# Two-layer trunk of gated linear recurrence, attention and convolutional feed-forward blocks

A Trainium2 kernel in Tile, and a series of changes to it. Each change is traced through the code, then its result is given.

Every product in `project` runs on TensorE as three passes, because each fp32 operand is divided, as in `Weights.get` and `split`, into a rounded high part and a low remainder. SBUF working space is 45 double-width places handed out by `Memory`, first freed first reused, each with its own tag and one slot. Three more places receive raw weights by DMA, and eight PSUM banks rotate through `bank`, `gbank` and `fresh_bank`. `Norm` gathers the sum `S` and the sum of squares `Q` chunk by chunk and half by half, centring on a mean of the early chunks, mostly before the tail chunks arrive. The framework orders conflicting reads and writes of a tile, and `kept` additionally stamps issue-order tokens so that the norm's instructions keep their code order on each engine.

## The inputs

The reference program's inputs, by name, type and shape:

~~~text
x: float32 [1, 512, 1024]
meta: float32 [16, 1024]
a_w_in: float32 [1, 1024, 3072]
a_conv_w: float32 [1, 4, 1536]
a_conv_b: float32 [1, 1536]
a_w_r: float32 [1, 16, 96, 96]
a_b_r: float32 [1, 1536]
a_w_i: float32 [1, 16, 96, 96]
a_b_i: float32 [1, 1536]
a_lambda: float32 [1, 1536]
a_w_out: float32 [1, 1536, 1024]
kv_w: float32 [1024, 2064]
kv_f_b: float32 [16]
b_w_in: float32 [1, 1024, 2048]
b_w_out: float32 [1, 1024, 1024]
f_w_in: float32 [2, 1024, 5632]
f_conv_w: float32 [2, 3, 5632]
f_conv_b: float32 [2, 5632]
f_w_out: float32 [2, 2816, 1024]
ln1_g: float32 [2, 1024]
ln1_b: float32 [2, 1024]
ln2_g: float32 [2, 1024]
ln2_b: float32 [2, 1024]
~~~

## The kernel

This version passes the check below. Parts that the changes do not touch are left out, as marked.

~~~python
import math
from contextlib import ExitStack
import concourse.bass as bass
import concourse.tile as tile
from concourse import mybir
from concourse._compat import with_exitstack
F32 = mybir.dt.float32
F32R = mybir.dt.float32r
AF = mybir.ActivationFunctionType
ALU = mybir.AluOpType
AX = mybir.AxisListType
D, SEQ, META = 1024, 512, 16
T = SEQ + META
RNN, FF, HEADS, HD = 1536, 2816, 16, 64
KD, KR, KF = D // 128, RNN // 128, FF // 128
ALPHA = 4.0 ** 0.25
EPS = 1e-5
PAD = 4
SLOT = PAD + T
NG, NL = 45, 3
AHEAD, EARLY, URGENT = 50, 200, 200
BEFORE = "g0 g0 g1 g1"
SUMMED = "p1 p1"
STARTED = "v1 p1 p1"
PLAN = [
    "- v1 v1 v1", "v1 p2 p2 p2", "g2 p2 g2 -", "p3 p3 p3 p3", "- g3 g3 p4", "p4 g4 p4 p4", "v2 v2 v2 v2", "v2 g4 p5 p5",
    "p5 p5 g5 g5", "p6 p6 p6 p6", "v3 v3 v3 v3+p7", "v3 g6 p7 p7", "p7 - g6 g7", "g7 e e e", "e e e e", "- e e e"]
LRU_W = 960
LRU_AT = {"00": 0, "11": 128, "22": 256, "2": 384, "1": 416, "mid": 544, "12": 672, "10": 704, "mid lo": 832}
ORDER = "R3 R4 R5 S0 L0 R6 S1 R7 R8 L1 R9 S2 R10 R11 L2 G0 S3 G1 L3 G2 F0 F1 F2 G3 F3 " \
    "G4 F4 G5 F5 G6 F6 G7 G8 G9 F7 F8 F9 G10 F10 G11 F11"
P_ACW, P_ACB, P_BR, P_BI, P_LAM = 0, 48, 60, 72, 84
P_FC = 96
P_LN = P_FC + 2 * 4 * 44
NPRM = P_LN + 2 * 4 * 8
class Slot:
    def __init__(self, ap):
        self.f, self.r = ap.bitcast(F32), ap.bitcast(F32R)
class Memory:
    def __init__(self, pool, n, name):
        self.pool, self.idle, self.count, self.name = pool, list(range(n)), 0, name
    def take(self, dtype):
        p = Place()
        p.owner, p.i = self, self.idle.pop(0)
        self.count += 1
        p.ap = self.pool.tile([128, 2 * SLOT], dtype, tag=f"{self.name}{p.i}", bufs=1, name=f"{self.name}_{self.count}")
        p.slots = [Slot(p.ap[:, :SLOT]), Slot(p.ap[:, SLOT:])]
        return p
class Place:
    def __getitem__(self, j):
        return self.slots[j]
    def free(self):
        self.owner.idle.append(self.i)
@with_exitstack
def trunk(ctx: ExitStack, tc: tile.TileContext, d, out):
    nc = tc.nc
    const = ctx.enter_context(tc.tile_pool(name="const", bufs=1))
    psum = ctx.enter_context(tc.tile_pool(name="psum", bufs=1, space=bass.MemoryType.PSUM))
    mem, loads = Memory(const, NG, "g"), Memory(const, NL, "l")
    turn, reserved = [0], set()
    def fresh_bank(i):
        return psum.tile([128, 512], F32, tag=f"b{i}", bufs=1, name="bank")
    def bank():
        while turn[0] % 8 in reserved:
            turn[0] += 1
        turn[0] += 1
        return fresh_bank((turn[0] - 1) % 8)
    prm = const.tile([128, NPRM], F32, name="prm")
    cst = const.tile([128, 272], F32, name="cst")
    small = const.tile([128, 176], F32, name="small")
    ones = const.tile([128, 128], F32, name="ones")
    fb = const.tile([128, HEADS], F32, name="fb")
    ident, tri = cst[:, 0:128], cst[:, 128:256]
    eps = small[:, 36:37]
    def col(i):
        return prm[:, i:i + 1]
    line, late = [None], [None]
    def kept(x, engine):
        if line[0]:
            tc.stamp_issue_order_token(x.ins, line[0] + engine)
        return x
    def tt(eng, o, a, b, op):
        return kept(eng.tensor_tensor(o, a, b, op=op), "v" if eng is nc.vector else "p")
    def stt(o, a, s, b, op0, op1):
        return kept(nc.vector.scalar_tensor_tensor(o, in0=a, scalar=s, in1=b, op0=op0, op1=op1), "v")
    def act(o, i, f, order=None, **k):
        x = nc.scalar.activation(o, i, f, **k)
        if order:
            tc.stamp_issue_order_token(x.ins, order)
            return x
        return kept(x, "a")
    def in_line(f):
        def run(*a, **k):
            line[0] = "norm"
            x = f(*a, **k)
            line[0] = None
            return x
        return run
    class Weights:
        def __init__(self, ap, per=8, width=128, pool=None, pool_step=1, soon=AHEAD):
            self.ap, self.per, self.width, self.pool, self.pool_step, self.soon = ap, per, width, pool, pool_step, soon
            self.live = {}
        def lows(self, n):
            by_pool = self.pool is not None and n >= self.pool and (n - self.pool) % self.pool_step == 0
            return nc.gpsimd if by_pool else nc.vector
        def get(self, i, engine=None):
            n = i // self.per
            if n not in self.live:
                w = self.per * self.width
                raw, hi, lo = loads.take(F32), mem.take(F32R), mem.take(F32R)
                with tc.high_priority(EARLY):
                    nc.sync.dma_start(raw.ap[:, :w], self.ap[n])
                with tc.high_priority(self.soon):
                    line[0] = late[0]
                    kept(nc.scalar.copy(hi.ap[:, :w], raw.ap[:, :w]), "a")
                    tt(engine or self.lows(n), lo.ap[:, :w], raw.ap[:, :w], hi.ap[:, :w].bitcast(F32), ALU.subtract)
                    line[0] = None
                raw.free()
                self.live[n] = hi, lo
            hi, lo = self.live[n]
            s = slice((i % self.per) * self.width, (i % self.per + 1) * self.width)
            return hi.ap[:, s], lo.ap[:, s]
        def ahead(self, n):
            for i in range(n):
                self.get(i * self.per)
        def drop(self, upto):
            for n in sorted(self.live):
                if (n + 1) * self.per <= upto:
                    for p in self.live.pop(n):
                        p.free()
    def mm(ps, w, x, first, last):
        nc.tensor.matmul(ps, lhsT=w, rhs=x, start=first, stop=last)
    def turned(ps, x):
        nc.tensor.transpose(ps, x, ident[:x.shape[0], :x.shape[0]])
    def project(ps, W, base, xs, cols, n=None, k0=0, between={}):
        n = n or len(xs)
        for k, x in enumerate(xs, k0):
            if k in between:
                between[k]()
            wh, wl = W.get(base + k)
            xh, xl = x[0].r[:, cols], x[1].r[:, cols]
            mm(ps, wh, xh, k == 0, False)
            mm(ps, wh, xl, False, False)
            mm(ps, wl, xh, False, k == n - 1)
    def project_all(units, xs, between={}):
        n = len(xs)
        for k, x in enumerate(xs):
            if k in between:
                between[k]()
            for ps, W, base, cols in units:
                project(ps, W, base, [x], cols, n, k)
    def split(p, src, cols, rows=slice(0, 128), func=AF.Copy, **k):
        act(p[0].r[rows, cols], src, AF.Copy)
        tt(nc.vector, p[1].r[rows, cols], src, p[0].f[rows, cols], ALU.subtract)
    def split_half(p, src, cols):
        act(p[0].r[:, cols], src, AF.Copy, scale=0.5)
        stt(p[1].r[:, cols], src, 0.5, p[0].f[:, cols], ALU.mult, ALU.subtract)
    def tok(a, n):
        return slice(PAD + a, PAD + a + n)
    A = slice(PAD, SLOT)
    nc.vector.memset(ones, 1.0 / D)
    nc.vector.memset(eps, EPS)
    act(small[:, 37:38], eps, AF.Sigmoid)
    warm = fresh_bank(7)
    for _ in range(11):
        nc.tensor.matmul(warm[:, 0:128], lhsT=ones, rhs=ones, start=True, stop=True)
    xs, x32 = [], [mem.take(F32) for _ in range(KD // 2)]
    W_rec0, W_rec = Weights(d["w_rec0"], per=3, pool=4), Weights(d["w_rec"], pool=1, pool_step=2)
    for k in range(KD):
        p = mem.take(F32R)
        for s in (p[0], p[1]):
            nc.gpsimd.memset(s.f[:, :PAD], 0.0)
        xs.append(p)
    for k in range(KD):
        w = x32[k // 2][k % 2].f[:, A]
        with tc.high_priority(EARLY):
            nc.sync.dma_start(w, d["x"][k])
        W_rec0.get(3 * k)
        with tc.high_priority(AHEAD):
            split(xs[k], w, A)
        if k == 3:
            nc.sync.dma_start(prm, d["prm"])
    def log1p_series(o, e, t1, t2):
        nc.vector.tensor_scalar(t1, e, 2.0, None, op0=ALU.add)
        nc.vector.reciprocal(t2, t1)
        tt(nc.vector, t1, e, t2, ALU.mult)
        tt(nc.vector, t2, t1, t1, ALU.mult)
        nc.vector.tensor_scalar(o, t2, 1.0 / 15.0, None, op0=ALU.mult)
        for n in (13, 11, 9, 7, 5, 3):
            stt(o, o, 1.0 / n, t2, ALU.add, ALU.mult)
        stt(o, o, 1.0, t1, ALU.add, ALU.mult)
        nc.vector.tensor_scalar(o, o, 2.0, None, op0=ALU.mult)
    m8, p4 = small[:, 0:12], small[:, 12:24]
    def decay_rates():
        lam = prm[:, P_LAM:P_LAM + KR]
        w0, w1, w2, w3 = (small[:, 40 + 12 * i:52 + 12 * i] for i in range(4))
        act(w0, lam, AF.Abs)
        act(w0, w0, AF.Exp, scale=-1.0)
        log1p_series(w3, w0, w1, w2)
        nc.vector.tensor_scalar(w1, lam, -1.0, 0.0, op0=ALU.mult, op1=ALU.max)
        tt(nc.vector, w1, w1, w3, ALU.add)
        nc.vector.tensor_scalar(m8, w1, -8.0, None, op0=ALU.mult)
        nc.vector.tensor_scalar(p4, w1, 4.0, None, op0=ALU.mult)
        nc.sync.dma_start(cst, d["cst"])
        nc.sync.dma_start(fb, d["fb"])
    class Norm:
        open = rest = None
        short = False
        def __init__(self, old, old32, halves, layer, which, tail, keep=True):
            self.old, self.old32, self.halves, self.tail, self.keep = old, old32, halves, tail, keep
            self.base = P_LN + (layer * 4 + which * 2) * 8
            self.rp, self.banks, self.script = None, {}, "fff|fm|f|f|f|fsss|fsss|fsssssssss".split("|")
        def r(self, m, c):
            return self.rp[m // 2][m % 2].f[:, c]
        def add(self, m, h, ps, first, final):
            t0, n = self.halves[h]
            c = tok(t0, n)
            if self.rp is None:
                self.rp = self.old32 or [mem.take(F32) for _ in range(KD // 2)]
            r = self.r(m, c)
            early = KD - self.tail
            if final and m >= early:
                in_line(self.late)(m, h, c, ps[:, :n])
                return
            if first and self.old32:
                stt(r, self.old32[m // 2][m % 2].f[:, c], ALPHA, ps[:, :n], ALU.mult, ALU.add)
            elif first:
                hi, lo = self.old[m].slots
                stt(r, lo.f[:, c], ALPHA, ps[:, :n], ALU.mult, ALU.add)
                stt(r, hi.f[:, c], ALPHA, r, ALU.mult, ALU.add)
            else:
                tt(nc.vector, r, r, ps[:, :n], ALU.add)
            if not final:
                return
            if m == 0 and h == 0:
                self.S, self.Q, self.X = mem.take(F32), mem.take(F32), mem.take(F32)
            S, s = self.S[0].f[:, c], self.S[1].f[:, c]
            if m == 1:
                tt(nc.gpsimd, S, self.r(0, c), r, ALU.add)
            elif 1 < m < early:
                tt(nc.vector if m == early - 1 else nc.gpsimd, S, S, r, ALU.add)
        def begin_all(self, m):
            if self.rp is None:
                self.rp = [mem.take(F32) for _ in range(KD // 2)]
            for t0, n in self.halves:
                c = tok(t0, n)
                r = self.r(m, c)
                hi, lo = self.old[m].slots
                nc.gpsimd.tensor_tensor(r, hi.f[:, c], lo.f[:, c], op=ALU.add)
                nc.gpsimd.tensor_scalar(r, r, ALPHA, 0.0, op0=ALU.mult, op1=ALU.add)
        def sum(self, m, h, ps):
            t0, n = self.halves[h]
            r = self.r(m, tok(t0, n))
            tt(nc.vector, r, r, ps[:, :n], ALU.add)
        def late(self, m, h, c, ps):
            r, S = self.r(m, c), self.S[0].f[:, c]
            tt(nc.vector, r, r, ps, ALU.add)
            tt(nc.vector, S, S, r, ALU.add)
            self.square(m, h, c)
        def center(self, h, first):
            for _ in self.centred(h, first):
                pass
        def centred(self, h, first=False):
            whole = self.short and h == 1
            t0, n = self.halves[h]
            c = tok(t0, n)
            early = KD - self.tail
            S, s = self.S[0].f[:, c], self.S[1].f[:, c]
            @in_line
            def begin():
                mean = bank()[:, :n]
                mm(mean, ones, S, True, True)
                act(s, mean, AF.Copy, scale=KD / early)
                stt(S, s, -float(early), S, ALU.mult, ALU.add)
            @in_line
            def one(k):
                r = self.r(k, c)
                if k < early or not first:
                    tt(nc.vector, r, r, s, ALU.subtract)
                elif self.old32:
                    stt(r, self.old32[k // 2][k % 2].f[:, c], ALPHA, s, ALU.mult, ALU.subtract)
                else:
                    hi, lo = self.old[k].slots
                    stt(r, lo.f[:, c], ALPHA, s, ALU.mult, ALU.subtract)
                    stt(r, hi.f[:, c], ALPHA, r, ALU.mult, ALU.add)
                if k < early or whole:
                    if k >= early:
                        tt(nc.vector, S, S, r, ALU.add)
                    self.square(k, h, c, whole)
            begin()
            yield
            for k in range(KD):
                one(k)
                yield
            in_line(act)(small[:, 38:39], self.X[1].f[:, c.start:c.start + 1], AF.Sqrt)
        def square(self, m, h, c, whole=False):
            r, q = self.r(m, c), self.Q[0].f[:, c]
            e = nc.vector if m >= KD - self.tail and not whole else nc.gpsimd
            if m == 0:
                act(q, r, AF.Square)
            else:
                x = (self.X[0], self.X[1], self.Q[1])[m % 3].f[:, c]
                act(x, r, AF.Square)
                tt(e, q, q, x, ALU.add)
        def places(self, h):
            n = self.halves[h][1]
            blocks = -(-n // 128)
            w = -(-n // blocks // 32) * 32
            return w, [min(i * w, n - w) for i in range(blocks)]
        def its_bank(self, i, h):
            if h == 0 and i not in self.banks:
                b = bank()
                self.banks[i] = (turn[0] - 1) % 8
                return b
            return fresh_bank(self.banks[i])
        @in_line
        def measure(self, h):
            t0 = self.halves[h][0]
            w, at = self.places(h)
            B = len(at)
            self.shift = self.its_bank(0, h)
            ps = self.shift[:, 496:]
            for q, src in enumerate((self.S[0], self.Q[0])):
                for i, o in enumerate(at):
                    mm(ps[:w, 4 * q + i:4 * q + i + 1], src.f[:, PAD + t0 + o:PAD + t0 + o + w], ones[:, 0:1], True, True)
            few = small[:, 144 + 16 * h:160 + 16 * h]
            sh, v = few[:w, 0:B], few[:w, 4:4 + B]
            kept(nc.vector.tensor_copy(sh, ps[:w, 0:B]), "v")
            tt(nc.vector, v, sh, sh, ALU.mult)
            tt(nc.vector, v, ps[:w, 4:4 + B], v, ALU.subtract)
            act(v, v, AF.Sqrt, bias=eps[:w])
            self.v = v
        def spread(self, h, new):
            chunk = in_line(self.chunk)
            yield in_line(self.begin)(h)
            for m in range(KD):
                yield chunk(h, m, new)
            yield in_line(self.lows)()
        def begin(self, h):
            t0, n = self.halves[h]
            c = tok(t0, n)
            w, at = self.places(h)
            kept(nc.vector.reciprocal(self.v, self.v), "v")
            few = small[:, 144 + 16 * h:160 + 16 * h]
            self.rstd = self.its_bank(1, h)
            for o, x in ((self.shift, few[:w, 0:4]), (self.rstd, few[:w, 4:8])):
                for i, a in enumerate(at):
                    mm(o[:, a:a + w], x[:, i:i + 1].broadcast_to([w, 128]), ident[:w, :w], True, True)
            s = self.S[1].f[:, c]
            act(s, self.shift[:, :n], AF.Copy)
            act(self.Q[0].f[:, c], self.rstd[:, :n], AF.Copy)
            for m in range(KD):
                r = self.r(m, c)
                if m < 3:
                    tt(nc.vector, r, r, self.shift[:, :n], ALU.subtract)
                else:
                    tt(nc.gpsimd, r, r, s, ALU.subtract)
        def chunk(self, h, m, new):
            t0, n = self.halves[h]
            c = tok(t0, n)
            r = self.r(m, c)
            g, b = col(self.base + m), col(self.base + 8 + m)
            stt(r, r, g, self.rstd[:, :n] if m < 2 else self.Q[0].f[:, c], ALU.mult, ALU.mult)
            p = new[m]
            act(p[0].r[:, c], r, AF.Identity, bias=b)
            self.lows()
            self.open = p[1].r[:, c], r, b, p[0].f[:, c], ALU.add, ALU.subtract
        def lows(self):
            if self.open:
                stt(*self.open)
            self.open = None
        def residual(self):
            for h, (t0, n) in enumerate(self.halves):
                for m in range(KD):
                    r = self.r(m, tok(t0, n))
                    nc.gpsimd.tensor_scalar(r, r, 1.0, col(self.base + 8 + m), op0=ALU.mult, op1=ALU.add)
        def fresh(self):
            new = []
            for m in range(KD):
                p = mem.take(F32R)
                for s in p.slots:
                    nc.gpsimd.memset(s.f[:, :PAD], 0.0)
                new.append(p)
            return new
        def close(self):
            keep = self.keep
            if keep:
                self.residual()
            for p in ([] if keep else self.rp) + [self.S, self.Q, self.X]:
                p.free()
            return self.rp if keep else None
    class LastNorm(Norm):
        def sums(self, h, parts, first, last):
            t0, n = self.halves[h]
            w, at = self.places(h)
            if first:
                self.stat, self.shift = [bank() for _ in range(2)], bank()
            for ps, x in zip(self.stat, parts):
                for i, o in enumerate(at):
                    start, stop = first and (last or i == 0), last and (first or i == len(at) - 1)
                    mm(ps[:w, i:i + 1], x.f[:, PAD + t0 + o:PAD + t0 + o + w], ones[:, 0:1], start, stop)
            mm(self.shift[:, :n], ones, parts[0].f[:, tok(t0, n)], first, last)
        @in_line
        def measure(self, h, parts=None):
            t0, n = self.halves[h]
            w, at = self.places(h)
            B = len(at)
            self.sums(h, parts or (self.S[0], self.Q[0]), not parts, True)
            few = small[:, 144 + 16 * h:160 + 16 * h]
            sh, v = few[:w, 0:B], few[:w, 4:4 + B]
            kept(nc.vector.tensor_copy(sh, self.stat[0][:w, 0:B]), "v")
            tt(nc.vector, v, sh, sh, ALU.mult)
            tt(nc.vector, v, self.stat[1][:w, 0:B], v, ALU.subtract)
            act(v, v, AF.Sqrt, bias=eps[:w])
            act(self.S[1].f[:, tok(t0, n)], self.shift[:, :n], AF.Copy)
            self.v = v
        def begin(self, h):
            t0, n = self.halves[h]
            c = tok(t0, n)
            w, at = self.places(h)
            kept(nc.vector.reciprocal(self.v, self.v), "v")
            self.rstd = bank()
            for i, a in enumerate(at):
                mm(self.rstd[:, a:a + w], self.v[:, i:i + 1].broadcast_to([w, 128]), ident[:w, :w], True, True)
            for m in range(KD):
                r = self.r(m, c)
                if m < 3:
                    tt(nc.vector, r, r, self.shift[:, :n], ALU.subtract)
                else:
                    tt(nc.gpsimd, r, r, self.S[1].f[:, c], ALU.subtract)
# ... lines 431 to 442 left out
    def out_products(W, base, ins, norm, m, h, held={}, between={}, get=bank):
        K = len(ins)
        t0, n = norm.halves[h]
        if (m, h) in held:
            ps, k, b = held[m, h]
            reserved.remove(b)
        else:
            ps, k = get(), 0
        project(ps[:, :n], W, base + m * K, ins[k:], tok(t0, n), K, k, between)
        if h == 1:
            W.drop(base + (m + 1) * K)
        return ps
    def out_unit(W, base, ins, norm, m, h, first, final, held={}, between={}, get=bank):
        norm.add(m, h, out_products(W, base, ins, norm, m, h, held, between, get), first, final)
    def out_hold(W, base, ins, K, norm, m, h):
        t0, w = norm.halves[h]
        ps = bank()
        reserved.add((turn[0] - 1) % 8)
        project(ps[:, :w], W, base + m * K, ins, tok(t0, w), K)
        return ps, len(ins), (turn[0] - 1) % 8
    def out_last(W, base, ins, norm, first, following, held={}):
        cut = KD - norm.tail
        for m in range(cut):
            for h in range(2):
                out_unit(W, base, ins, norm, m, h, first, True, held)
        for V, n in following:
            V.ahead(n)
        norm.center(0, first)
        K = len(ins)
        for m in range(cut, KD):
            with tc.high_priority(URGENT):
                out_unit(W, base, ins, norm, m, 0, first, True, held)
            if m == cut:
                norm.center(1, first)
        norm.new = new = norm.fresh()
        norm.steps = [norm.spread(i, new) for i in range(2)]
        def step(n):
            for _ in range(n):
                next(norm.steps[0])
        hooks = {cut: {K - 1: lambda: norm.measure(0)}, cut + 1: {3: lambda: step(1), K - 1: lambda: step(2)}}
        for m in range(cut, KD):
            with tc.high_priority(URGENT):
                out_unit(W, base, ins, norm, m, 1, first, True, {}, hooks.get(m, {}))
                if m > cut and m < KD - 1:
                    step(1)
        for p in ins + (norm.old if first and not norm.old32 else []):
            p.free()
        return new
    def out_short(parts, norm, following, held):
        cut, norm.short = KD - norm.tail, True
        def ahead(i):
            late[0] = "norm"
            following.get(i * KD, nc.gpsimd if i == 3 else nc.vector)
            late[0] = None
        for m in range(cut):
            for h in range(2):
                out_unit(*parts[m], norm, m, h, False, True, held)
        waiting = {}
        with tc.high_priority(URGENT):
            for m in range(cut, KD):
                waiting[m] = out_products(*parts[m], norm, m, 0, held)
                if m == cut:
                    norm.center(0, False)
            norm.banks = {0: 2, 1: 3}
            reserved.update(norm.banks.values())
            for m in waiting:
                norm.add(m, 0, waiting[m], False, True)
        norm.new = norm.fresh()
        norm.steps = [norm.spread(i, norm.new) for i in range(2)]
        hooks = {1: lambda: norm.measure(0), 5: lambda: next(norm.steps[0])}
        early = {KD - 2: (0, 1, 3), KD - 1: (2,)}
        for m in range(cut, KD):
            with tc.high_priority(URGENT):
                W, base, ins = parts[m]
                ps = out_products(W, base, ins, norm, m, 1, {}, hooks if m == KD - 1 else {})
                in_line(norm.sum)(m, 1, ps)
            for i in early.get(m, ()):
                ahead(i)
        reserved.clear()
        turn[0] = 4
        norm.rest = norm.centred(1)
        norm.script = "cfcfcfcc|c|f|f|fcfc|c|fmsfsf|fssssssss".split("|")
        for p in parts[KD - 1][2]:
            p.free()
        return norm.new
    def out_end(W, base, ins, norm, held):
        cut = KD - norm.tail
        last = KD - 1
        norm.steps = [norm.spread(i, None) for i in range(2)]
        with tc.high_priority(URGENT):
            for h in range(2):
                for m in range(KD):
                    between = {}
                    if h and m == last:
                        between[len(ins) - 1] = lambda: norm.sums(1, (norm.S[0], norm.Q[0]), True, False)
                    ps = out_products(W, base, ins, norm, m, h, held, between)
                    if m == cut:
                        norm.center(h, False)
                    if h and m == last:
                        in_line(norm.sum)(m, h, ps)
                    else:
                        norm.add(m, h, ps, False, True)
                    if h and m == 0:
                        norm.measure(0)
                    elif h:
                        next(norm.steps[0], None)
                        next(norm.steps[0], None)
            x = (norm.X[0], norm.X[1], norm.Q[1])[last % 3]
            c = tok(*norm.halves[1])
            in_line(act)(x.f[:, c], norm.r(last, c), AF.Square)
            norm.measure(1, (norm.rp[last // 2][last % 2], x))
            for _ in norm.steps[1]:
                pass
    def rest(norm):
        first, second = norm.steps
        moves = {"f": lambda: next(first, None), "s": lambda: next(second, None),
                 "m": lambda: norm.measure(1), "c": lambda: next(norm.rest, None)}
        def before(k):
            late[0] = "norm"
            with tc.high_priority(URGENT):
                for move in norm.script[k]:
                    moves[move]()
        return {k: lambda k=k: before(k) for k in range(KD)}
    HALVES = [(0, 272), (272, 256)]
    NEED = [(14, 258), (272, 256)]
    used = {}
    def gbank(first, n):
        used[first] = used.get(first, -1) + 1
        return fresh_bank(first + used[first] % n)
    W_lru, W_gate = Weights(d["w_lru"], per=1, width=LRU_W, pool=0), Weights(d["w_gate"], soon=20)
    xc, ax, stacks = [], [], {}
    def stack(g):
        x0, x1, x2 = xc[3 * g:3 * g + 3]
        p, e = mem.take(F32R), mem.take(F32R)
        first, second, ends = p[0], p[1], e[0]
        f0, f1, f2 = (ax[3 * g + i][1].f for i in range(3))
        stacks[g] = p, e
        def high(o, to, x, of):
            nc.gpsimd.tensor_scalar(o.r[to, A], x[of, A], 1.0, 0.0, op0=ALU.mult, op1=ALU.add)
        def low(o, to, p, x, of):
            tt(nc.vector, o.r[to, A], x[of, A], p[0].f[of, A], ALU.subtract)
        r = [slice(32 * i, 32 * i + 32) for i in range(4)]
        top, bottom = slice(0, 64), slice(64, 128)
        high(ends, r[3], f0, r[3])
        low(ends, r[2], x0, f0, r[3])
        high(first, top, f1, top)
        low(first, bottom, x1, f1, top)
        high(second, bottom, f1, bottom)
        low(second, top, x1, f1, bottom)
        high(ends, r[0], f2, r[0])
        low(ends, r[1], x2, f2, r[0])
    def recurrent_first():
        first = {}
        for k in range(KD):
            for m in range(3):
                for t0, n in HALVES:
                    if k == 0:
                        first[m, t0] = fresh_bank(len(first))
                    project(first[m, t0][:, :n + 4], W_rec0, 3 * k + m - k, xs[k:k + 1], slice(t0, t0 + n + 4), KD, k)
        W_rec0.drop(3 * KD)
        for m in range(3):
            recurrent_in(m, first)
    def recurrent_in(m, first=None):
        q = mem.take(F32)
        x = q[1]
        p = mem.take(F32R)
        for t0, n in HALVES:
            if first:
# ... lines 611 to 623 left out
    def lru(g):
        gates = []
        for mc in range(3):
            m = 3 * g + mc
            ri = mem.take(F32)
            for gate, bias in ((0, P_BR), (1, P_BI)):
                wh, wl = W_lru.get(2 * g + gate)
                p, e = stacks[g]
                x, x1 = xc[3 * g + mc], xc[3 * g + 1]
                parts = {0: [(wh, "1", p[0]), (wl, "10", x1[0])], 1: [(wh, "mid", e[0]), (wl, "mid lo", e[0])],
                         2: [(wh, "2", p[1]), (wl, "12", x1[0])]}[mc]
                parts = [(wh, str(11 * mc).zfill(2), x[0]), (wh, str(11 * mc).zfill(2), x[1]), (wl, str(11 * mc).zfill(2), x[0])] + parts
                for t0, n in HALVES:
                    ps = gbank(4, 4)
                    c = tok(t0, n)
                    for i, (w, name, y) in enumerate(parts):
                        o = LRU_AT[name]
                        mm(ps[:, :n], w[:, o:o + 128], y.r[:, c], i == 0, i == len(parts) - 1)
                    act(ri[gate].f[:, c], ps[:, :n], AF.Sigmoid, bias=col(bias + m), order="lru")
            gates.append(ri)
        W_lru.drop(2 * g + 2)
        for p in stacks.pop(g):
            p.free()
        for mc in range(3):
            m = 3 * g + mc
            r = gates[mc][0].f[:, A]
            act(ax[m][0].f[:, A], r, AF.Exp, scale=m8[:, m:m + 1], order="lru")
            act(r, r, AF.Tanh, scale=p4[:, m:m + 1], order="lru")
        for mc in range(3):
            r = gates[mc][0].f[:, A]
            act(r, r, AF.Sqrt, order="lru")
        for mc in range(3):
            m = 3 * g + mc
            r, i = (s.f[:, A] for s in gates[mc].slots)
            a, x = (s.f[:, A] for s in ax[m].slots)
            stt(r, a, 1.0, r, ALU.add, ALU.mult)
            tt(nc.gpsimd, i, i, x, ALU.mult)
            tt(nc.vector, r, r, i, ALU.mult)
            nc.vector.tensor_tensor_scan(x, a, r, initial=0.0, op0=ALU.mult, op1=ALU.add)
            gates[mc].free()
            xc[m].free()
    ps_in = []
    def gate_project(m):
        q = ax[m]
        for t0, n in HALVES:
            ps = gbank(0, 4)
            c = tok(t0, n)
            project(ps[:, :n], W_gate, m * KD, xs, c)
            if m < KR - 3:
                act(q[0].f[:, c], ps[:, :n], AF.Copy)
            else:
                act(q[0].f[:, c], ps[:, :n], AF.Gelu_apprx_tanh, order="lru")
        W_gate.drop((m + 1) * KD)
    def gate_finish(m):
        q, p = ax[m], mem.take(F32R)
        if m < KR - 3:
            act(q[0].f[:, A], q[0].f[:, A], AF.Gelu_apprx_tanh, order="lru")
        tt(nc.vector, q[1].f[:, A], q[0].f[:, A], q[1].f[:, A], ALU.mult)
        split(p, q[1].f[:, A], A)
        q.free()
        ps_in.append(p)
    steps = {"R": recurrent_in, "S": stack, "L": lru, "G": gate_project, "F": gate_finish}
    recurrent_first()
    decay_rates()
    for step in ORDER.split():
        steps[step[0]](int(step[1:]))
    for p in xs:
        p.free()
    W_fin = [Weights(d[f"w_fin{i}"]) for i in range(2)]
    W_aout, norm = Weights(d["w_aout"]), Norm(None, x32, HALVES, 0, 0, 2)
    held = {(0, i): out_hold(W_aout, 0, ps_in[:-1], KR, norm, 0, i) for i in range(2)}
    h = out_last(W_aout, 0, ps_in, norm, True, [(W_fin[0], 4)], held)
    def conv_ffn(layer, before, halves, norm, following):
        h, h32 = before.new, before.rp
        norm.old32 = h32
        W, V = W_fin[layer], Weights(d[f"w_fout{layer}"])
        base = P_FC + layer * 4 * 44
        cols = slice(PAD + halves[0][0], PAD + halves[1][0] + halves[1][1])
        gs, ts = [], {}
        def conv(m, v, half, ps):
            t0, n = halves[half]
            i = base + 22 * v + m
            x = ts[m][v].f[:, tok(t0, n)]
            act(x, ps[:, 2:n + 2], AF.Identity, scale=col(i + 88), bias=col(i + 132))
            stt(x, ps[:, 1:n + 1], col(i + 44), x, ALU.mult, ALU.add)
            stt(x, ps[:, 0:n], col(i), x, ALU.mult, ALU.add)
            if half == 1:
                W.drop((2 * m + v + 1) * KD)
        def part(m, v, half):
            t0, n = halves[half]
            ps = bank()
            return ps[:, :n + 2], W, (2 * m + v) * KD, slice(PAD + t0 - 2, PAD + t0 + n)
        def first_chunks():
            mv = [(m, v) for m in range(2) for v in range(2)]
            for half in range(2):
                units = [part(m, v, half) for m, v in mv]
                project_all(units, h, {} if half else rest(before))
                if half == 0:
                    for m in range(2):
                        ts[m] = mem.take(F32)
                for (m, v), u in zip(mv, units):
                    conv(m, v, half, u[0])
            before.close()
        def gated(m):
            t = ts[m]
            a, b = t[0].f[:, cols], t[1].f[:, cols]
            act(a, a, AF.Gelu_apprx_tanh)
            tt(nc.vector, b, a, b, ALU.mult)
            p = mem.take(F32R)
            split(p, b, cols)
            t.free()
            gs.append(p)
# ... lines 736 to 767 left out
    R = slice(0, HEADS)
# ... lines 769 to 776 left out
    def forget():
        act(e, z, AF.Abs)
        act(e, e, AF.Exp, scale=-1.0)
        log1p_series(lg, e, t1, t2)
        stt(z, z, 0.0, lg, ALU.min, ALU.subtract)
        hi, lo = lf.ap[:, 0:80], lf.ap[:, 80:160]
        act(hi, z, AF.Copy)
        tt(nc.vector, lo, z, hi.bitcast(F32), ALU.subtract)
    def forget_sums():
        for t0, n in HALVES:
# ... lines 787 to 795 left out
            C = [cs[0].r[32 * i:32 * i + HEADS, c] for i in range(4)]
# ... lines 797 to 802 left out
    sg, sg0 = [], const.tile([128, 8, 2], F32, name="sg0")
# ... lines 804 to 818 left out
    VT = [(0, 16)] + [(16 + 128 * i, 128) for i in range(4)]
    V = {}
    def value_weights(quarter, k):
        return W_v.get((quarter - 1) * KD + k) if quarter else W_v0.get(k)
# ... lines 823 to 837 left out
    def value_place(quarter, ti, ps):
        w = 256 if quarter else 256 + HEADS
        return ps[:VT[ti][1] if ti else 48, :w]
# ... lines 841 to 869 left out
    def value_unit(quarter, ti):
        ps = value_place(quarter, ti, gbank(0, 2))
        for k in range(KD):
            value_part(quarter, ti, ps, k)
        value_done(quarter, ti, ps)
    nc.gpsimd.memset(xm.bitcast(F32), 0.0)
    QB, KB = [[mem.take(F32R) for _ in range(2)] for _ in range(2)]
    PM, MP = mem.take(F32R), mem.take(F32R)
# ... lines 878 to 888 left out
    def pair_unit(j, which, half, ps=None):
# ... lines 890 to 894 left out
        W = W_q if which else W_k
# ... lines 896 to 918 left out
    def pair_start(j):
        bias_rows(j)
        pair_unit(j, 0, 0)
    def bias_rows(j):
        for hp in range(2):
            r, o = 2 * j + hp, 64 - 64 * hp
            nc.sync.dma_start(QB[j % 2][hp].f[o + 2:o + 4, :T], cs[0].f[r:r + 33:32, A])
            nc.sync.dma_start(KB[j % 2][hp].f[o:o + 2, :T], cs[0].f[64 + r:97 + r:32, A])
    m0 = const.tile([2, HEADS, META], F32, name="m0")
    st0 = const.tile([2, 3, HEADS], F32, name="st0")
    heads = {}
    def scores(i):
        j, hp = i // 2, i % 2
        ka, qa, kb, qb = pairs[j][0], pairs[j][1], KB[j % 2], QB[j % 2]
        XY = mem.take(F32)
        Z = heads[i - 1][2] if hp else mem.take(F32)
        X, Y, Z0 = XY[0], XY[1], Z[hp]
        P = [None, X.f[:, 0:144], X.f[:, 144:416], Y.f[:, 0:400], Z0.f[:, 0:528]]
# ... lines 937 to 976 left out
    def weigh_early(i):
        P = heads[i][0]
# ... lines 979 to 990 left out
    def weigh_meta(i):
        P, pm = heads[i][0], PM[i % 2]
        bm = gbank(5, 3)
        for ti in range(1, 5):
            turned(bm[0:16, (ti - 1) * 128:ti * 128], P[ti][:, 0:16])
        act(pm.r[0:16, 0:512], bm[0:16, :], AF.Copy)
        act(pm.r[64:80, 0:512], bm[0:16, :], AF.Copy)
        tt(nc.vector, pm.r[32:48, 0:512], bm[0:16, :], pm.f[0:16, 0:512], ALU.subtract)
    def weigh_late(i):
        P, E3 = heads[i][0], heads[i][5][i % 2]
        b3 = gbank(5, 3)
        for ti in range(3, 5):
            turned(b3[:, (ti - 3) * 128:(ti - 2) * 128], P[ti][:, 272:400])
        act(E3.r[:, 0:256], b3[:, :256], AF.Copy)
        tt(nc.vector, E3.r[:, 256:512], b3[:, :256], E3.f[:, 0:256], ALU.subtract)
        heads[i][1].free()
        if i % 2:
            heads[i][2].free()
# ... lines 1009 to 1051 left out
    def meta_weigh(heads):
        ps = gbank(5, 3)
        for i in heads:
            turned(ps[0:16, 2 * i:2 * i + 2], m0[:, i, :])
        pm, c = MP[0], slice(2 * heads[0], 2 * heads[-1] + 2)
        act(pm.r[0:16, c], ps[0:16, c], AF.Copy)
        act(pm.r[64:80, c], ps[0:16, c], AF.Copy)
        tt(nc.vector, pm.r[32:48, c], ps[0:16, c], pm.f[0:16, c], ALU.subtract)
    def meta_mix(heads):
        ps = gbank(5, 3)
        for i in heads:
            j = i // 2
            mm(ps[:, 2 * i:2 * i + 2], V[0, j // 4][0].r[0:80, (j % 4) * 128:(j % 4) * 128 + 128], MP[0].r[0:80, 2 * i:2 * i + 2], True, True)
        js = slice(heads[0] // 2, heads[-1] // 2 + 1)
        for hp in range(2):
            o = ps[own[hp], 0:32].rearrange("p (j x q) -> p j x q", x=2, q=2)[:, js, hp, :]
            x = sg0[own[hp], js]
            stt(x, x, 1.0, o, ALU.add, ALU.mult)
    def meta_rows(j):
        split_half(og[j], sg0[:, j, :], tok(14, 2))
    W_bout = [Weights(d[f"w_bout{i}"], per) for i, per in enumerate((6, 5, 8))]
    norm, held = Norm(h, None, NEED, 1, 0, 3), {}
    def early_unit(m, half):
        out_unit(W_bout[0], 0, og[:6], norm, m, half, True, False, get=lambda: gbank(0, 2))
    def hold(m):
        held[m, 0] = out_hold(W_bout[2], -5 * KD, og[:6], KD, norm, m, 0)
    def unit(f, *a):
        return lambda: f(*a)
# ... lines 1080 to 1084 left out
    def run(names):
        for name in names:
            tasks[name].pop(0)()
# ... lines 1088 to 1170 left out
    conv_ffn(1, norm, halves, LastNorm(None, None, halves, 1, 1, 4, keep=False), [])
def _tiles(w, order=None):
    k, m = w.shape
    return w.reshape(k // 128, 128, m // 128, 128).transpose(2, 0, 1, 3)
def _pack(t, per=8):
    n, p, c = t.shape
    return t.reshape(n // per, per, p, c).transpose(0, 2, 1, 3).reshape(n // per, p, per * c)
def _cols(v):
    return v.reshape(-1, 128).T
# ... lines 1180 to 1236 left out
def kernel(**inputs):
# ... lines 1238 to 1242 left out
    aps = {k: nc.dram_tensor(k + "_d", v.shape, mybir.dt.from_np(v.dtype), kind="ExternalInput").ap() for k, v in arrays.items()}
    out = nc.dram_tensor("out_d", (KD, 128, SEQ), F32, kind="ExternalOutput").ap()
# ... lines 1245 to 1251 left out
~~~

## The check

Each version is built for the chip and then run in the instruction-level simulator with its race detector on. The run must end, and the outputs must be finite and agree with the reference within bounds. A version can fail by a data race (a PSUM bank conflict among them), a semaphore race, a deadlock, NaN or inf, wrong values, a read of memory that it has not written, or a refusal by the build. The simulator fills memory that was never written with NaN and refuses most reads of bytes that still belong to an earlier tile. Tile gives a tile its slot at its first write; tiles of one tag take their slots in the order in which the code first writes them, while other ready work may be reordered; a deadlock over slots is found when the kernel is built.

## Change 1, to the kernel above

~~~diff
--- before.py
+++ after.py
@@ -27,8 +27,8 @@
     "p5 p5 g5 g5", "p6 p6 p6 p6", "v3 v3 v3 v3+p7", "v3 g6 p7 p7", "p7 - g6 g7", "g7 e e e", "e e e e", "- e e e"]
 LRU_W = 960
 LRU_AT = {"00": 0, "11": 128, "22": 256, "2": 384, "1": 416, "mid": 544, "12": 672, "10": 704, "mid lo": 832}
-ORDER = "R3 R4 R5 S0 L0 R6 S1 R7 R8 L1 R9 S2 R10 R11 L2 G0 S3 G1 L3 G2 F0 F1 F2 G3 F3 " \
-    "G4 F4 G5 F5 G6 F6 G7 G8 G9 F7 F8 F9 G10 F10 G11 F11"
+ORDER = "S0 G0 R3 R4 G1 L0 R5 S1 G2 R6 G3 R7 L1 F0 F1 F2 R8 S2 G4 R9 G5 R10 L2 F3 F4 F5 G6 R11 S3 G7 G8 G9 " \
+    "L3 F6 F7 F8 G10 G11 F9 F10 F11"
 P_ACW, P_ACB, P_BR, P_BI, P_LAM = 0, 48, 60, 72, 84
 P_FC = 96
 P_LN = P_FC + 2 * 4 * 44
@@ -171,15 +171,6 @@
         for s in (p[0], p[1]):
             nc.gpsimd.memset(s.f[:, :PAD], 0.0)
         xs.append(p)
-    for k in range(KD):
-        w = x32[k // 2][k % 2].f[:, A]
-        with tc.high_priority(EARLY):
-            nc.sync.dma_start(w, d["x"][k])
-        W_rec0.get(3 * k)
-        with tc.high_priority(AHEAD):
-            split(xs[k], w, A)
-        if k == 3:
-            nc.sync.dma_start(prm, d["prm"])
     def log1p_series(o, e, t1, t2):
         nc.vector.tensor_scalar(t1, e, 2.0, None, op0=ALU.add)
         nc.vector.reciprocal(t2, t1)
@@ -203,6 +194,18 @@
         nc.vector.tensor_scalar(p4, w1, 4.0, None, op0=ALU.mult)
         nc.sync.dma_start(cst, d["cst"])
         nc.sync.dma_start(fb, d["fb"])
+    for k in range(KD):
+        w = x32[k // 2][k % 2].f[:, A]
+        with tc.high_priority(EARLY):
+            nc.sync.dma_start(w, d["x"][k])
+        W_rec0.get(3 * k)
+        with tc.high_priority(AHEAD):
+            split(xs[k], w, A)
+        if k == 1:
+            nc.sync.dma_start(prm[:, :P_FC], d["prm"][:, :P_FC])
+        if k == KD - 1:
+            nc.sync.dma_start(prm[:, P_FC:], d["prm"][:, P_FC:])
+            decay_rates()
     class Norm:
         open = rest = None
         short = False
@@ -575,22 +578,20 @@
         x0, x1, x2 = xc[3 * g:3 * g + 3]
         p, e = mem.take(F32R), mem.take(F32R)
         first, second, ends = p[0], p[1], e[0]
-        f0, f1, f2 = (ax[3 * g + i][1].f for i in range(3))
         stacks[g] = p, e
-        def high(o, to, x, of):
-            nc.gpsimd.tensor_scalar(o.r[to, A], x[of, A], 1.0, 0.0, op0=ALU.mult, op1=ALU.add)
-        def low(o, to, p, x, of):
-            tt(nc.vector, o.r[to, A], x[of, A], p[0].f[of, A], ALU.subtract)
+        def move(o, to, x, of):
+            nc.sync.dma_start(o.f[to, A], x.f[of, A])
         r = [slice(32 * i, 32 * i + 32) for i in range(4)]
         top, bottom = slice(0, 64), slice(64, 128)
-        high(ends, r[3], f0, r[3])
-        low(ends, r[2], x0, f0, r[3])
-        high(first, top, f1, top)
-        low(first, bottom, x1, f1, top)
-        high(second, bottom, f1, bottom)
-        low(second, top, x1, f1, bottom)
-        high(ends, r[0], f2, r[0])
-        low(ends, r[1], x2, f2, r[0])
+        with tc.high_priority(EARLY):
+            move(first, top, x1[0], top)
+            move(first, bottom, x1[1], top)
+            move(ends, r[3], x0[0], r[3])
+            move(ends, r[2], x0[1], r[3])
+            move(ends, r[0], x2[0], r[0])
+            move(ends, r[1], x2[1], r[0])
+            move(second, bottom, x1[0], bottom)
+            move(second, top, x1[1], bottom)
     def recurrent_first():
         first = {}
         for k in range(KD):
@@ -642,6 +643,7 @@
                     act(ri[gate].f[:, c], ps[:, :n], AF.Sigmoid, bias=col(bias + m), order="lru")
             gates.append(ri)
         W_lru.drop(2 * g + 2)
+        scanned.add(g)
         for p in stacks.pop(g):
             p.free()
         for mc in range(3):
@@ -657,34 +659,45 @@
             r, i = (s.f[:, A] for s in gates[mc].slots)
             a, x = (s.f[:, A] for s in ax[m].slots)
             stt(r, a, 1.0, r, ALU.add, ALU.mult)
-            tt(nc.gpsimd, i, i, x, ALU.mult)
+            tt(nc.vector, i, i, x, ALU.mult)
             tt(nc.vector, r, r, i, ALU.mult)
             nc.vector.tensor_tensor_scan(x, a, r, initial=0.0, op0=ALU.mult, op1=ALU.add)
             gates[mc].free()
             xc[m].free()
-    ps_in = []
+    ps_in, gated_by, scanned, room, rooms = [], {}, set(), [], {}
     def gate_project(m):
-        q = ax[m]
+        if m // 3 in scanned:
+            o = ax[m][0]
+        else:
+            if not room:
+                place = mem.take(F32)
+                room.extend((place, i) for i in range(2))
+            place, i = room.pop(0)
+            o, rooms[m] = place[i], place
+        gated_by[m] = o
         for t0, n in HALVES:
-            ps = gbank(0, 4)
+            ps = gate_bank(m, t0)
             c = tok(t0, n)
             project(ps[:, :n], W_gate, m * KD, xs, c)
-            if m < KR - 3:
-                act(q[0].f[:, c], ps[:, :n], AF.Copy)
+            if m < KR - 2:
+                act(o.f[:, c], ps[:, :n], AF.Copy)
             else:
-                act(q[0].f[:, c], ps[:, :n], AF.Gelu_apprx_tanh, order="lru")
+                act(o.f[:, c], ps[:, :n], AF.Gelu_apprx_tanh, order="lru")
         W_gate.drop((m + 1) * KD)
+    def gate_bank(m, t0):
+        return fresh_bank(6 + (t0 > 0)) if m == 0 else gbank(0, 4)
     def gate_finish(m):
-        q, p = ax[m], mem.take(F32R)
-        if m < KR - 3:
-            act(q[0].f[:, A], q[0].f[:, A], AF.Gelu_apprx_tanh, order="lru")
-        tt(nc.vector, q[1].f[:, A], q[0].f[:, A], q[1].f[:, A], ALU.mult)
+        q, p, o = ax[m], mem.take(F32R), gated_by[m].f[:, A]
+        if m < KR - 2:
+            act(o, o, AF.Gelu_apprx_tanh, order="lru")
+        tt(nc.vector, q[1].f[:, A], o, q[1].f[:, A], ALU.mult)
         split(p, q[1].f[:, A], A)
         q.free()
+        if m in rooms and rooms[m] not in [rooms[k] for k in rooms if k > m]:
+            rooms[m].free()
         ps_in.append(p)
     steps = {"R": recurrent_in, "S": stack, "L": lru, "G": gate_project, "F": gate_finish}
     recurrent_first()
-    decay_rates()
     for step in ORDER.split():
         steps[step[0]](int(step[1:]))
     for p in xs:
~~~

The change reorders `ORDER`, loads `prm` in two parts with `decay_rates` called earlier, fills `stacks` by DMA copies, and lets `gate_project` write into places from `room` for groups not yet in `scanned`. Two things are to be checked: whether a place shared through `room` and `rooms` is freed only after both halves are finished with, and whether the copies in `stack` deliver the same high and low rows.

`G0` and `G1` run before `L0` and share one place, which `F1` frees when no later key names it. `G3` runs before `L1`, takes a second place B, uses `B[0]` and leaves `(B, 1)` in `room`. At `F3` no key above 3 exists, so `rooms[m].free()` puts B at the end of `idle` with `(B, 1)` still listed. `G9` runs before `L3`, pops that entry and writes `B[1]`, which `F9` reads. B is handed back before its second half is used, and `F9` hands it back again.

The eight `move` calls put `x[0]` and `x[1]` rows where `high` and `low` put them, so `stack` holds.

After `F3`, 25 of 45 places are live, so B is twentieth in `idle`. The steps up to `G9` take 16 and `L3` takes `ri`, `hi`, `lo`; its next `hi`, for `W_lru.get(7)`, inherits B's single slot. The slot waits for `F9`'s multiply, the multiply for `L3`'s scan into `ax[9][1]`, the scan for the second gate's sigmoid, the sigmoid for matmuls on this `hi`. The build deadlocks.

Verdict: it deadlocks.

Result: the version deadlocked.

~~~text
DeadlockException: Deadlock detected!
Tile g_131_2062 (needed by I-2065, InstTensorCopy from kernel.py::115) is waiting for a slot of tag 'g15' of pool 'const' (bufs=1); all of that tag's slots are held by g_69_993.
Tile l_38_2305 (needed by I-2308, InstDMACopy from kernel.py::112) is waiting for a slot of tag 'l1' of pool 'const' (bufs=1); all of that tag's slots are held by l_35_2061.
Tile l_42_2510 (needed by I-2513, InstDMACopy from kernel.py::112) is waiting for a slot of tag 'l2' of pool 'const' (bufs=1); all of that tag's slots are held by l_39_2335.
Tile l_43_2582 (needed by I-2585, InstDMACopy from kernel.py::112) is waiting for a slot of tag 'l0' of pool 'const' (bufs=1); all of that tag's slots are held by l_40_2408.
[cut]
~~~

## Change 2, to the kernel above

This one passes the check and is taken as given; some later changes start from it.

~~~diff
--- before.py
+++ after.py
@@ -68,6 +68,7 @@
     prm = const.tile([128, NPRM], F32, name="prm")
     cst = const.tile([128, 272], F32, name="cst")
     small = const.tile([128, 176], F32, name="small")
+    shifts = const.tile([128, 2 * KD], F32, name="shifts")
     ones = const.tile([128, 128], F32, name="ones")
     fb = const.tile([128, HEADS], F32, name="fb")
     ident, tri = cst[:, 0:128], cst[:, 128:256]
@@ -203,8 +204,12 @@
         nc.vector.tensor_scalar(p4, w1, 4.0, None, op0=ALU.mult)
         nc.sync.dma_start(cst, d["cst"])
         nc.sync.dma_start(fb, d["fb"])
+    def norm_shifts():
+        for i in range(2):
+            b = prm[:, P_LN + 32 * i + 8:P_LN + 32 * i + 16]
+            nc.vector.tensor_scalar(shifts[:, KD * i:KD * i + KD], b, ALPHA, None, op0=ALU.mult)
     class Norm:
-        open = rest = None
+        open = rest = shifted = None
         short = False
         def __init__(self, old, old32, halves, layer, which, tail, keep=True):
             self.old, self.old32, self.halves, self.tail, self.keep = old, old32, halves, tail, keep
@@ -229,7 +234,7 @@
                 stt(r, lo.f[:, c], ALPHA, ps[:, :n], ALU.mult, ALU.add)
                 stt(r, hi.f[:, c], ALPHA, r, ALU.mult, ALU.add)
             else:
-                tt(nc.vector, r, r, ps[:, :n], ALU.add)
+                self.take(r, m, ps[:, :n])
             if not final:
                 return
             if m == 0 and h == 0:
@@ -248,13 +253,18 @@
                 hi, lo = self.old[m].slots
                 nc.gpsimd.tensor_tensor(r, hi.f[:, c], lo.f[:, c], op=ALU.add)
                 nc.gpsimd.tensor_scalar(r, r, ALPHA, 0.0, op0=ALU.mult, op1=ALU.add)
+        def take(self, r, m, ps):
+            if self.shifted is None:
+                tt(nc.vector, r, r, ps, ALU.add)
+            else:
+                i = KD * self.shifted + m
+                stt(r, r, shifts[:, i:i + 1], ps, ALU.add, ALU.add)
         def sum(self, m, h, ps):
             t0, n = self.halves[h]
-            r = self.r(m, tok(t0, n))
-            tt(nc.vector, r, r, ps[:, :n], ALU.add)
+            self.take(self.r(m, tok(t0, n)), m, ps[:, :n])
         def late(self, m, h, c, ps):
             r, S = self.r(m, c), self.S[0].f[:, c]
-            tt(nc.vector, r, r, ps, ALU.add)
+            self.take(r, m, ps)
             tt(nc.vector, S, S, r, ALU.add)
             self.square(m, h, c)
         def center(self, h, first):
@@ -351,7 +361,7 @@
             act(self.Q[0].f[:, c], self.rstd[:, :n], AF.Copy)
             for m in range(KD):
                 r = self.r(m, c)
-                if m < 3:
+                if m < 3 or self.short:
                     tt(nc.vector, r, r, self.shift[:, :n], ALU.subtract)
                 else:
                     tt(nc.gpsimd, r, r, s, ALU.subtract)
@@ -369,11 +379,6 @@
             if self.open:
                 stt(*self.open)
             self.open = None
-        def residual(self):
-            for h, (t0, n) in enumerate(self.halves):
-                for m in range(KD):
-                    r = self.r(m, tok(t0, n))
-                    nc.gpsimd.tensor_scalar(r, r, 1.0, col(self.base + 8 + m), op0=ALU.mult, op1=ALU.add)
         def fresh(self):
             new = []
             for m in range(KD):
@@ -384,8 +389,6 @@
             return new
         def close(self):
             keep = self.keep
-            if keep:
-                self.residual()
             for p in ([] if keep else self.rp) + [self.S, self.Q, self.X]:
                 p.free()
             return self.rp if keep else None
@@ -490,11 +493,9 @@
         return new
     def out_short(parts, norm, following, held):
         cut, norm.short = KD - norm.tail, True
-        def ahead(i):
-            late[0] = "norm"
-            following.get(i * KD, nc.gpsimd if i == 3 else nc.vector)
-            late[0] = None
         for m in range(cut):
+            if m:
+                following.get((m - 1) * KD)
             for h in range(2):
                 out_unit(*parts[m], norm, m, h, False, True, held)
         waiting = {}
@@ -510,14 +511,11 @@
         norm.new = norm.fresh()
         norm.steps = [norm.spread(i, norm.new) for i in range(2)]
         hooks = {1: lambda: norm.measure(0), 5: lambda: next(norm.steps[0])}
-        early = {KD - 2: (0, 1, 3), KD - 1: (2,)}
         for m in range(cut, KD):
             with tc.high_priority(URGENT):
                 W, base, ins = parts[m]
                 ps = out_products(W, base, ins, norm, m, 1, {}, hooks if m == KD - 1 else {})
                 in_line(norm.sum)(m, 1, ps)
-            for i in early.get(m, ()):
-                ahead(i)
         reserved.clear()
         turn[0] = 4
         norm.rest = norm.centred(1)
@@ -685,6 +683,7 @@
     steps = {"R": recurrent_in, "S": stack, "L": lru, "G": gate_project, "F": gate_finish}
     recurrent_first()
     decay_rates()
+    norm_shifts()
     for step in ORDER.split():
         steps[step[0]](int(step[1:]))
     for p in xs:
@@ -695,7 +694,7 @@
     h = out_last(W_aout, 0, ps_in, norm, True, [(W_fin[0], 4)], held)
     def conv_ffn(layer, before, halves, norm, following):
         h, h32 = before.new, before.rp
-        norm.old32 = h32
+        norm.old32, norm.shifted = h32, layer
         W, V = W_fin[layer], Weights(d[f"w_fout{layer}"])
         base = P_FC + layer * 4 * 44
         cols = slice(PAD + halves[0][0], PAD + halves[1][0] + halves[1][1])
~~~

## Change 3, on top of change 2

~~~diff
--- before.py
+++ after.py
@@ -209,7 +209,7 @@
             b = prm[:, P_LN + 32 * i + 8:P_LN + 32 * i + 16]
             nc.vector.tensor_scalar(shifts[:, KD * i:KD * i + KD], b, ALPHA, None, op0=ALU.mult)
     class Norm:
-        open = rest = shifted = None
+        open = shifted = None
         short = False
         def __init__(self, old, old32, halves, layer, which, tail, keep=True):
             self.old, self.old32, self.halves, self.tail, self.keep = old, old32, halves, tail, keep
@@ -271,7 +271,6 @@
             for _ in self.centred(h, first):
                 pass
         def centred(self, h, first=False):
-            whole = self.short and h == 1
             t0, n = self.halves[h]
             c = tok(t0, n)
             early = KD - self.tail
@@ -293,19 +292,17 @@
                     hi, lo = self.old[k].slots
                     stt(r, lo.f[:, c], ALPHA, s, ALU.mult, ALU.subtract)
                     stt(r, hi.f[:, c], ALPHA, r, ALU.mult, ALU.add)
-                if k < early or whole:
-                    if k >= early:
-                        tt(nc.vector, S, S, r, ALU.add)
-                    self.square(k, h, c, whole)
+                if k < early:
+                    self.square(k, h, c)
             begin()
             yield
             for k in range(KD):
                 one(k)
                 yield
             in_line(act)(small[:, 38:39], self.X[1].f[:, c.start:c.start + 1], AF.Sqrt)
-        def square(self, m, h, c, whole=False):
+        def square(self, m, h, c):
             r, q = self.r(m, c), self.Q[0].f[:, c]
-            e = nc.vector if m >= KD - self.tail and not whole else nc.gpsimd
+            e = nc.vector if m >= KD - self.tail or self.short and h else nc.gpsimd
             if m == 0:
                 act(q, r, AF.Square)
             else:
@@ -359,9 +356,9 @@
             s = self.S[1].f[:, c]
             act(s, self.shift[:, :n], AF.Copy)
             act(self.Q[0].f[:, c], self.rstd[:, :n], AF.Copy)
-            for m in range(KD):
+            for m in range(2 if self.short else KD):
                 r = self.r(m, c)
-                if m < 3 or self.short:
+                if m < 3:
                     tt(nc.vector, r, r, self.shift[:, :n], ALU.subtract)
                 else:
                     tt(nc.gpsimd, r, r, s, ALU.subtract)
@@ -370,6 +367,8 @@
             c = tok(t0, n)
             r = self.r(m, c)
             g, b = col(self.base + m), col(self.base + 8 + m)
+            if self.short and m > 1:
+                tt(nc.vector, r, r, self.S[1].f[:, c], ALU.subtract)
             stt(r, r, g, self.rstd[:, :n] if m < 2 else self.Q[0].f[:, c], ALU.mult, ALU.mult)
             p = new[m]
             act(p[0].r[:, c], r, AF.Identity, bias=b)
@@ -494,32 +493,33 @@
     def out_short(parts, norm, following, held):
         cut, norm.short = KD - norm.tail, True
         for m in range(cut):
-            if m:
-                following.get((m - 1) * KD)
+            if m > 0:
+                following.get((m - 1) * KD, nc.vector)
             for h in range(2):
                 out_unit(*parts[m], norm, m, h, False, True, held)
-        waiting = {}
         with tc.high_priority(URGENT):
             for m in range(cut, KD):
-                waiting[m] = out_products(*parts[m], norm, m, 0, held)
+                ps = out_products(*parts[m], norm, m, 0, held)
                 if m == cut:
                     norm.center(0, False)
+                norm.add(m, 0, ps, False, True)
             norm.banks = {0: 2, 1: 3}
             reserved.update(norm.banks.values())
-            for m in waiting:
-                norm.add(m, 0, waiting[m], False, True)
+            norm.center(1, False)
         norm.new = norm.fresh()
         norm.steps = [norm.spread(i, norm.new) for i in range(2)]
-        hooks = {1: lambda: norm.measure(0), 5: lambda: next(norm.steps[0])}
+        def step(n):
+            for _ in range(n):
+                next(norm.steps[0])
+        hooks = {cut: {7: lambda: norm.measure(0)}, cut + 2: {1: lambda: step(1)}}
         for m in range(cut, KD):
             with tc.high_priority(URGENT):
-                W, base, ins = parts[m]
-                ps = out_products(W, base, ins, norm, m, 1, {}, hooks if m == KD - 1 else {})
-                in_line(norm.sum)(m, 1, ps)
+                out_unit(*parts[m], norm, m, 1, False, True, {}, hooks.get(m, {}))
+        with tc.high_priority(URGENT):
+            step(2)
         reserved.clear()
         turn[0] = 4
-        norm.rest = norm.centred(1)
-        norm.script = "cfcfcfcc|c|f|f|fcfc|c|fmsfsf|fssssssss".split("|")
+        norm.script = "f|f|fm|f|fs|fs|fss|ssssss".split("|")
         for p in parts[KD - 1][2]:
             p.free()
         return norm.new
@@ -554,7 +554,7 @@
     def rest(norm):
         first, second = norm.steps
         moves = {"f": lambda: next(first, None), "s": lambda: next(second, None),
-                 "m": lambda: norm.measure(1), "c": lambda: next(norm.rest, None)}
+                 "m": lambda: norm.measure(1)}
         def before(k):
             late[0] = "norm"
             with tc.high_priority(URGENT):
~~~

The change makes `out_short` centre half 1 before its tail products, moves most shift subtractions from `begin` into `chunk`, and rewrites the hooks and `script`. Two things are to be checked: whether `S` and `Q` of half 1 count every chunk once, all relative to the same centre, and whether the steps of `spread` write each chunk of `new`, shifted once, before `project_all` reads it.

`norm.center(1, False)` now follows the five early chunks and precedes half 1's tail products. `centred` turns `S` into the early sum about `s`, subtracts that `s` from all eight chunks, and squares only those under `if k < early`. Chunks 5 to 7 arrive through `out_unit`: `late` adds the product to an already centred `r`, then adds `r` to `S` and its square to `Q`. Each chunk counts once about one centre. In half 0, `norm.add` for chunk 5 likewise follows `norm.center(0, False)`.

`begin` shifts chunks 0 and 1; `chunk` shifts 2 to 7 by `self.S[1]`, the copy of the shift. The hook and `step(2)` run half 0's `begin` and chunks 0 and 1. Each `chunk` writes the previous chunk's low part, so the `f` at k makes chunk k+2 and low k+1. Chunk 7 and low 6 come at k = 5, where half 1's first `chunk` also writes low 7. Hence both parts of chunk k stand before product k. The ten `s` moves end at k = 7, before half 1's `project_all`, so nothing is read early.

Verdict: it passes the check.

Result: the version passed the check.

## Change 4, on top of change 2

~~~diff
--- before.py
+++ after.py
@@ -506,20 +506,21 @@
                     norm.center(0, False)
             norm.banks = {0: 2, 1: 3}
             reserved.update(norm.banks.values())
-            for m in waiting:
-                norm.add(m, 0, waiting[m], False, True)
+            norm.center(1, False)
         norm.new = norm.fresh()
         norm.steps = [norm.spread(i, norm.new) for i in range(2)]
-        hooks = {1: lambda: norm.measure(0), 5: lambda: next(norm.steps[0])}
+        def step(n):
+            for _ in range(n):
+                next(norm.steps[0])
+        hooks = {cut: {7: lambda: norm.measure(0)}, cut + 2: {1: lambda: step(1)}}
         for m in range(cut, KD):
             with tc.high_priority(URGENT):
-                W, base, ins = parts[m]
-                ps = out_products(W, base, ins, norm, m, 1, {}, hooks if m == KD - 1 else {})
-                in_line(norm.sum)(m, 1, ps)
+                out_unit(*parts[m], norm, m, 1, False, True, {}, hooks.get(m, {}))
+        with tc.high_priority(URGENT):
+            step(2)
         reserved.clear()
         turn[0] = 4
-        norm.rest = norm.centred(1)
-        norm.script = "cfcfcfcc|c|f|f|fcfc|c|fmsfsf|fssssssss".split("|")
+        norm.script = "f|f|fm|f|fs|fs|fss|ssssss".split("|")
         for p in parts[KD - 1][2]:
             p.free()
         return norm.new
~~~

The change replaces the `norm.add` loop over `waiting` in `out_short` with `norm.center(1, False)`, sends half 1's tail through `out_unit`, and rewrites the hooks and `script`. Two things are to be checked: whether the half 0 products held in `waiting` reach `r`, `S` and `Q` before `measure(0)`, and whether `centred` with `whole` counts each half 1 tail chunk once, with its product included.

`waiting` collects three PSUM products, chunks 5 to 7 of half 0. Its only reader was `norm.add(m, 0, waiting[m], False, True)`, which the diff deletes. `late` therefore never runs for half 0: `r` of those chunks stays the residual minus `s`, without the attention output, and neither `S` nor `Q` receives them. `measure(0)` still multiplies by `ones`, which is 1/1024, so its mean and variance cover five chunks of eight. An unread bank stops neither the build nor the run.

In half 1, `whole` is true, since `self.short and h == 1`. `norm.center(1, False)` now runs before the tail products, and for k = 5 to 7 it adds `r` to `S` and calls `square`. `out_unit` then reaches `late`, which adds the product, adds `r` to `S` again and squares again. Each tail chunk counts twice, the first time without its product.

Half 0 loses the attention term in features 640 to 1023, and both halves are scaled by wrong statistics. The run ends with finite but wrong values.

Verdict: it gives wrong values.

Result: the version gave wrong values.

~~~text
output 0 (1, 512, 1024): relative error 3.389e-01 (under 2e-2 is asked for); farthest at (0, 26, 877): -0.9032303690910339 for -4.099900722503662
~~~

## Change 5, on top of change 3

~~~diff
--- before.py
+++ after.py
@@ -300,9 +300,9 @@
                 one(k)
                 yield
             in_line(act)(small[:, 38:39], self.X[1].f[:, c.start:c.start + 1], AF.Sqrt)
-        def square(self, m, h, c):
+        def square(self, m, h, c, whole=False):
             r, q = self.r(m, c), self.Q[0].f[:, c]
-            e = nc.vector if m >= KD - self.tail or self.short and h else nc.gpsimd
+            e = nc.vector if m >= KD - self.tail and not whole else nc.gpsimd
             if m == 0:
                 act(q, r, AF.Square)
             else:
~~~

The change gives `square` a `whole` parameter and selects its adding engine by tail position alone, so squares of early chunks in half 1 of the short norm are added on `nc.gpsimd`. Two things are to be checked: whether additions into `Q` and reuse of the `X` scratch stay ordered across both engines, and whether the issue-order tokens stamped by `kept` remain satisfiable with those additions in the other line.

No caller passes `whole`, so `e` is `nc.vector` for chunks 5 to 7 and `nc.gpsimd` for chunks 1 to 4, in both halves. In half 1 an activation first writes `Q[0]`, four additions on `nc.gpsimd` follow, and `late` makes three on `nc.vector`. All name the same columns of `Q[0]`, so the framework makes each addition wait for the one before, across engines too. Scratch alternates by `m % 3`: `X[1]` serves chunks 1, 4 and 7, and the square of chunk 4 waits until chunk 1's addition has read it. All operands lie in SBUF; the Trainium skill's page "GPSIMD Engine Reference" gives that engine no PSUM access.

`in_line` sets the line to `norm`, so `kept` stamps these additions `normp` and the subtractions `normv`. Each line fixes code order on its engine. Every operand also comes from a line above: the subtraction, then the square, then the addition. Token edges and data edges all point from earlier to later code, so these form no circle, and `measure(1)` reads a complete `Q[0]`.

Verdict: it passes the check.

Result: the version passed the check.

## Change 6, on top of change 3

~~~diff
--- before.py
+++ after.py
@@ -494,15 +494,14 @@
         cut, norm.short = KD - norm.tail, True
         for m in range(cut):
             if m > 0:
-                following.get((m - 1) * KD, nc.vector)
+                following.get((m - 1) * KD, nc.vector if m % 2 else nc.gpsimd)
             for h in range(2):
                 out_unit(*parts[m], norm, m, h, False, True, held)
         with tc.high_priority(URGENT):
             for m in range(cut, KD):
-                ps = out_products(*parts[m], norm, m, 0, held)
+                out_unit(*parts[m], norm, m, 0, False, True, held)
                 if m == cut:
                     norm.center(0, False)
-                norm.add(m, 0, ps, False, True)
             norm.banks = {0: 2, 1: 3}
             reserved.update(norm.banks.values())
             norm.center(1, False)
~~~

The change alternates the engine passed to `following.get` and, in `out_short`, replaces separate `out_products` and `norm.add` calls with `out_unit`, placing the add for chunk `cut` ahead of `norm.center(0, False)`. Two things are to be checked: whether `S` and `Q` of half 0 take chunk `cut` relative to the same centre as the other chunks, and whether the `nc.gpsimd` low parts are complete before their matmuls.

`out_unit` calls `norm.add` directly after the products. For chunk 5, `early` is 5, so `add` goes to `late` while `norm.center(0, False)` is still to come. `late` adds the raw `r` to `S` and calls `square(5, 0, c)`. There `m` is not 0, so the activation writes scratch `Q[1]`, as 5 % 3 is 2, and `tt(e, q, q, x, ALU.add)` reads `Q[0]`. The line that first fills `Q[0]` is `act(q, r, AF.Square)` for chunk 0, reached only from `one(0)` inside that later `center`.

The low parts from `nc.gpsimd` are written to `lo.ap` by a tracked instruction, and their matmuls wait for it, so that place holds.

`Q` was taken at chunk 0 and received its slot with the write of `Q[1]`. `Q[0]` is read with no write, on bytes that an earlier tile of that place left, and the simulator refuses it. The uncentred chunk in `S` also spoils the mean that `center` divides among five chunks, but that only yields wrong numbers, on a chip as well; the refused read stops the run first.

Verdict: it reads memory that it has not written, or goes out of bounds.

Result: the version read memory that it had not written, or went out of bounds.

~~~text
RuntimeError: Attempt to read data for sbuf tensor g_579_11561 (id: 752) accessed memory that's potentially conflicting with
  - g_566_11352 (line 46, id: 734)
~~~
